# A change to a kernel

A Trainium2 kernel in raw Bass for eight cores. Each change is traced through the code before it is run; then its result is given, and at the end why.

## The inputs

From the reference program:

~~~python
D_MODEL = 1024
BATCH = 4
SEQ = 4096
DEPTH = 1
CHUNK = 64
Q_BLOCK = 128
HEAD_DIM = 64
ROPE_THETA = 10000.0
EPS = 1e-6
N_DIFF_HEADS = 4
DIFF_V_DIM = 2 * HEAD_DIM
DIFF_QK = N_DIFF_HEADS * 2 * HEAD_DIM
DIFF_V = N_DIFF_HEADS * DIFF_V_DIM
N_FOX_HEADS = 8
FOX_W = N_FOX_HEADS * HEAD_DIM
MIX_W = DIFF_V + FOX_W
PROJ_WIDTHS = (DIFF_QK, DIFF_QK, DIFF_V, FOX_W, FOX_W, FOX_W, N_FOX_HEADS)
D_IN = sum(PROJ_WIDTHS)
N_GROUPS = 4
EXPERTS_PER_GROUP = 4
N_EXPERTS = N_GROUPS * EXPERTS_PER_GROUP
TOP_K_IN_GROUP = 2
D_EXPERT = D_MODEL // 2
def setup_inputs(seed: int = 0) -> dict:
    key = jax.random.key(seed)
    ks = jax.random.split(key, 20)
    f32 = jnp.float32
    nrm = lambda k, shape, s: jax.random.normal(k, shape, f32) * s
    gain = lambda k, shape: 1.0 + 0.02 * jax.random.normal(k, shape, f32)
    return {
        "x": jax.random.normal(ks[0], (BATCH, SEQ, D_MODEL), f32),
        "norm_attn_g": gain(ks[1], (DEPTH, D_MODEL)),
        "w_in": nrm(ks[2], (DEPTH, D_MODEL, D_IN), D_MODEL ** -0.5),
        "b_forget": jax.random.uniform(ks[3], (DEPTH, N_FOX_HEADS), f32, 1.0, 4.0),
        "lambda_q1": nrm(ks[4], (DEPTH, HEAD_DIM), 0.1),
        "lambda_k1": nrm(ks[5], (DEPTH, HEAD_DIM), 0.1),
        "lambda_q2": nrm(ks[6], (DEPTH, HEAD_DIM), 0.1),
        "lambda_k2": nrm(ks[7], (DEPTH, HEAD_DIM), 0.1),
        "diff_norm_g": gain(ks[8], (DEPTH, DIFF_V_DIM)),
        "w_out": nrm(ks[9], (DEPTH, MIX_W, D_MODEL), MIX_W ** -0.5),
        "norm_ffn_g": gain(ks[10], (DEPTH, D_MODEL)),
        "router_group_w": nrm(ks[11], (DEPTH, D_MODEL, N_GROUPS), D_MODEL ** -0.5),
        "router_group_b": nrm(ks[12], (DEPTH, N_GROUPS), 0.01),
        "router_expert_w": nrm(ks[13], (DEPTH, D_MODEL, N_EXPERTS), D_MODEL ** -0.5),
        "router_expert_b": nrm(ks[14], (DEPTH, N_EXPERTS), 0.01),
        "w_gate": nrm(ks[15], (DEPTH, N_EXPERTS, D_MODEL, D_EXPERT), D_MODEL ** -0.5),
        "w_up": nrm(ks[16], (DEPTH, N_EXPERTS, D_MODEL, D_EXPERT), D_MODEL ** -0.5),
        "w_down": nrm(ks[17], (DEPTH, N_EXPERTS, D_EXPERT, D_MODEL), D_EXPERT ** -0.5),
        "norm_final_g": gain(ks[18], (D_MODEL,)),
    }
~~~

## The kernel

This version passes the check below. Parts that the changes do not touch are left out, as marked.

~~~python
import numpy as np
import ml_dtypes
from contextlib import ExitStack
import concourse.bass as bass
import concourse.mybir as mybir
from concourse.bass_utils import run_bass_kernel_spmd
F32 = mybir.dt.float32
BF16 = mybir.dt.bfloat16
I32 = mybir.dt.int32
AF = mybir.ActivationFunctionType
ALU = mybir.AluOpType
AX = mybir.AxisListType
EPS = 1e-6
LAM_INIT = 0.8 - 0.6 * 1.0
NEXP = 16
CAP = 512
NSLOT = NEXP * CAP
# ... lines 18 to 46 left out
def build():
# ... lines 48 to 52 left out
    w_in = din("w_in", [1024, 3080])
# ... lines 54 to 75 left out
    wg_d = din("wg", [16, 1024, 512])
    wu_d = din("wu", [16, 1024, 512])
    wd_d = din("wd", [16, 512, 1024])
# ... lines 79 to 84 left out
    with ExitStack() as es:
        uniq = [0]
        def sb(sc, name, shape, dt):
            uniq[0] += 1
            return sc.enter_context(nc.sbuf_tensor("s%d_%s" % (uniq[0], name), list(shape), dt))
        def sem(sc, name):
            uniq[0] += 1
            return sc.enter_context(nc.semaphore("m%d_%s" % (uniq[0], name)))
# ... lines 93 to 107 left out
        def w_cols(ap):
            return ap.rearrange("(c p) n -> p c n", p=128)
# ... lines 110 to 187 left out
        with ExitStack() as pa:
# ... lines 189 to 197 left out
            with ExitStack() as sw:
# ... lines 199 to 229 left out
                with nc.Block() as block:
# ... lines 231 to 247 left out
                    def _(e):
# ... lines 249 to 252 left out
                        for blk in range(NBLK):
                            if blk + 2 < NBLK:
                                sweep_act(e, t, blk + 2)
                            if blk < 8:
                                for tt in range(4):
                                    n = blk * 4 + tt
                                    e.wait_ge(v_done, n + 1)
                                    e.activation(out=Vd[:, n, :, 0:128],
                                                 in_=banks[6 + tt % 2][:].rearrange("p (h d) -> p h d", h=4),
                                                 func=AF.Copy).then_inc(v_kept, 1)
                    @block.vector
                    def _(e):
# ... lines 265 to 281 left out
                        for blk in range(NBLK):
                            if blk + 2 < NBLK:
                                sweep_dve(e, t, blk + 2, hT_free)
                            b2 = blk % 2
                            e.wait_ge(trig_in[b2], 32 * (blk // 2 + 1))
                            for h in range(4):
# ... lines 288 to 292 left out
                                e.tensor_tensor(out=t1[k % 2][:], in0=banks[ba][:], in1=ct[b2][:], op=ALU.mult).then_inc(turned_by, 1)
                                e.wait_ge(projected, 2 * k + 2)
                                e.tensor_tensor(out=t2[k % 2][:], in0=banks[bb][:], in1=sn[b2][:], op=ALU.mult).then_inc(turned_by, 1)
                    @block.gpsimd
                    def _(e):
                        e.dma_start(out=wA[:], in_=w_cols(w_in[:, 512:1024])).then_inc(wA_in, 16)
                        e.dma_start(out=wB[:], in_=w_cols(wks_d)).then_inc(wB_in, 16)
                        e.dma_start(out=wC[:], in_=w_cols(w_in[:, 1024:1536])).then_inc(wC_in, 16)
                        for blk in range(NBLK):
                            if blk == 8:
                                e.wait_ge(projected, 64)
                                e.dma_start(out=wA[:], in_=w_cols(w_in[:, 0:512])).then_inc(wA_in, 16)
                                e.dma_start(out=wB[:], in_=w_cols(wqs_d)).then_inc(wB_in, 16)
# ... lines 306 to 527 left out
        with ExitStack() as pb:
# ... lines 529 to 541 left out
            with ExitStack() as sw:
# ... lines 543 to 565 left out
                with nc.Block() as block:
# ... lines 567 to 576 left out
                    def _(e):
                        e.dma_start(out=wA[:], in_=w_cols(w_in[:, 2048:2560])).then_inc(wA_in, 16)
                        e.dma_start(out=wB[:], in_=w_cols(w_in[:, 2560:3072])).then_inc(wB_in, 16)
                        e.dma_start(out=wF[:], in_=w_cols(w_in[:, 3072:3080])).then_inc(wF_in, 16)
                        e.wait_ge(projected, 32)
                        e.dma_start(out=wA[:], in_=w_cols(w_in[:, 1536:2048])).then_inc(wA_in, 16)
                    @block.scalar
                    def _(e):
                        sweep_act(e, t, 0)
                        sweep_act(e, t, 1)
                        for blk in range(NBLK):
                            if blk + 2 < NBLK:
                                sweep_act(e, t, blk + 2)
                            for hp in range(4):
# ... lines 591 to 594 left out
                                e.activation(out=dst, in_=banks[2 + k % 3][:], func=AF.Copy,
# ... lines 596 to 832 left out
        with ExitStack() as pc:
# ... lines 834 to 841 left out
            with ExitStack() as c1:
# ... lines 843 to 903 left out
                with nc.Block() as block:
                    @block.sync
                    def _(e):
                        e.dma_start(out=rw32[:], in_=w_cols(rw_d)).then_inc(const_in, 16)
# ... lines 908 to 918 left out
                    def _(e):
# ... lines 920 to 926 left out
                        for tk in range(16):
                            for k in range(2):
# ... lines 929 to 933 left out
                                e.activation(out=hmT32[tk % 2][:, 4 * k:4 * k + 4, :], in_=banks[bk][:].rearrange("p (c t) -> p c t", c=4),
                                             func=AF.Copy).then_inc(hm_kept, 1)
# ... lines 936 to 940 left out
                    def _(e):
                        e.dma_start(out=wo[:], in_=w_cols(w_out)).then_inc(wo_in, 16)
# ... lines 943 to 1002 left out
                        e.wait_ge(rt_step, 10)
                        e.scalar_tensor_tensor(out=EL2[:], in0=oh1[:], scalar=-1e30, in1=EL[:], op0=ALU.mult, op1=ALU.add).then_inc(rt_step, 1)
                        e.wait_ge(rt_step, 11)
                        e.tensor_reduce(out=m2[:], in_=EL2[:], axis=AX.X, op=ALU.max).then_inc(rt_step, 1)
                        e.wait_ge(rt_step, 12)
                        e.tensor_tensor(out=oh2[:], in0=EL2[:], in1=bc3(m2, 16), op=ALU.is_equal).then_inc(rt_step, 1)
                        e.wait_ge(rt_step, 13)
                        e.tensor_tensor(out=dd[:], in0=m2[:], in1=m1[:], op=ALU.subtract).then_inc(rt_step, 1)
                        e.wait_ge(rt_exp, 2)
                        e.tensor_scalar(out=w1[:], in0=dd[:], scalar1=1.0, scalar2=None, op0=ALU.add).then_inc(rt_step, 1)
                        e.wait_ge(rt_step, 15)
                        e.reciprocal(out=w1[:], in_=w1[:]).then_inc(rt_step, 1)
                        e.wait_ge(rt_step, 16)
                        e.tensor_tensor(out=w1[:], in0=w1[:], in1=gw[:], op=ALU.mult).then_inc(rt_step, 1)
                        e.wait_ge(rt_step, 17)
                        e.tensor_tensor(out=w2[:], in0=dd[:], in1=w1[:], op=ALU.mult).then_inc(rt_step, 1)
                        e.tensor_copy(out=w12[:, 0, :], in_=w1[:]).then_inc(rt_step, 1)
                        e.tensor_tensor(out=Mb[:], in0=oh1[:], in1=oh2[:], op=ALU.add).then_inc(rt_step, 1)
                        e.wait_ge(rt_step, 18)
                        e.tensor_copy(out=w12[:, 1, :], in_=w2[:]).then_inc(rt_step, 1)
                        e.wait_ge(ranked, 2)
                        e.tensor_reduce(out=cmax[:], in_=banks[1][:, 0:16], axis=AX.X, op=ALU.max).then_inc(rt_step, 1)
                        e.wait_ge(rt_step, 22)
                        e.tensor_scalar(out=cmax[:], in0=cmax[:], scalar1=OVF_AT, scalar2=None, op0=ALU.is_gt).then_inc(rt_step, 1)
                        e.wait_ge(rt_step, 23)
                        e.tensor_copy(out=ovf[:], in_=cmax[:]).then_inc(rt_step, 1)
                        rank = banks[0][:, 0:256].rearrange("p (a b) -> p a b", a=16)
                        e.tensor_tensor(out=slotf[:], in0=rank, in1=ebase[:], op=ALU.add).then_inc(rt_step, 1)
                        e.wait_ge(rt_step, 25)
                        e.tensor_tensor(out=okf[:], in0=slotf[:], in1=ebase[:], op=ALU.subtract).then_inc(rt_step, 1)
                        e.wait_ge(rt_step, 26)
                        e.tensor_scalar(out=okf[:], in0=okf[:], scalar1=float(CAP), scalar2=1.0e6, op0=ALU.is_ge, op1=ALU.mult).then_inc(rt_step, 1)
                        e.wait_ge(rt_step, 27)
                        e.tensor_tensor(out=slotf[:], in0=slotf[:], in1=okf[:], op=ALU.add).then_inc(rt_step, 1)
                        e.wait_ge(rt_step, 28)
                        e.tensor_tensor(out=okf[:], in0=slotf[:], in1=oh1[:], op=ALU.mult).then_inc(rt_step, 1)
                        e.wait_ge(rt_step, 29)
                        e.tensor_reduce(out=posf[:, 0, :], in_=okf[:], axis=AX.X, op=ALU.add).then_inc(rt_step, 1)
                        e.wait_ge(rt_step, 30)
                        e.tensor_tensor(out=okf[:], in0=slotf[:], in1=oh2[:], op=ALU.mult).then_inc(rt_step, 1)
                        e.wait_ge(rt_step, 31)
                        e.tensor_reduce(out=posf[:, 1, :], in_=okf[:], axis=AX.X, op=ALU.add).then_inc(rt_step, 1)
                        e.wait_ge(rt_step, 32)
                        e.tensor_copy(out=pos[:], in_=posf[:]).then_inc(pos_ok, 1)
                        e.tensor_tensor(out=oh1[:], in0=oh1[:], in1=bc3(w1, 16), op=ALU.mult).then_inc(rt_step, 1)
                        e.tensor_tensor(out=oh2[:], in0=oh2[:], in1=bc3(w2, 16), op=ALU.mult).then_inc(rt_step, 1)
                        e.wait_ge(rt_step, 34)
                        e.tensor_tensor(out=comb[:], in0=oh1[:], in1=oh2[:], op=ALU.add)
                    @block.tensor
                    def _(e):
                        e.wait_ge(wo_in, 16)
                        for tk in range(16):
                            for hf in range(2):
                                if tk >= 1:
                                    e.wait_ge(x2_ok, 2 * tk - 1 + hf)
                                mm_group(e, banks[hf][:], [(OT[:, c, tk * 128:(tk + 1) * 128], wo[:, c, hf * 512:(hf + 1) * 512]) for c in range(8)]
                                         ).then_inc(out_done, 1)
                        e.wait_ge(const_in, 16 * 7)
                        for tk in range(16):
                            e.wait_ge(hm_ok, tk + 1)
                            for k in range(2):
                                bk = 2 + 2 * (tk % 2) + k
                                if tk >= 2:
                                    e.wait_ge(hm_kept, 2 * (tk - 2) + k + 1)
                                for c in range(4 * k, 4 * k + 4):
                                    last = e.transpose(out=banks[bk][:, (c % 4) * 128:(c % 4 + 1) * 128],
                                                       in_=hm32[tk % 2][:, c * 128:(c + 1) * 128], identity=identf[:])
                                last.then_inc(hm_turned, 1)
                            e.wait_ge(hm_kept, 2 * tk + 2)
                            if tk >= 2:
                                e.wait_ge(logit_ok, tk - 1)
                            mm_group(e, banks[6 + tk % 2][:, 0:20], [(hmT32[tk % 2][:, c, :], rw32[:, c, :]) for c in range(8)]
                                     ).then_inc(routed, 1)
                        e.wait_ge(rt_step, STEP_MB)
                        for tk in range(16):
                            last = mm_group(e, banks[0][:, tk * 16:(tk + 1) * 16],
                                            [(onesb[:], Mb[:, tp, :]) for tp in range(tk)] + [(ustrict[:], Mb[:, tk, :])])
                        last.then_inc(ranked, 1)
                        mm_group(e, banks[1][:, 0:16], [(onesb[:], Mb[:, tp, :]) for tp in range(16)]).then_inc(ranked, 1)
            with ExitStack() as c2:
# ... lines 1083 to 1089 stand in the diff
                xgT = [sb(c2, "xgT%d" % i, [128, 8, CAP], BF16) for i in range(2)]
                ysb = [sb(c2, "ysb%d" % i, [128, 1024], F32) for i in range(2)]
                ygl = []
                for wb in wgb + wub + wdb:
# ... lines 1094 to 1140 stand in the diff
                    if gq >= 2:
                        e.wait_ge(s["silued"], gq - 1)
                    mm_group(e, banks[bg][:], [(wgb[b2][:, c, ft * 128:(ft + 1) * 128], rhs_of(c)) for c in range(8)]).then_inc(s["gated"], 1)
                    if gq >= 2:
                        e.wait_ge(s["acted"], gq - 1)
                    mm_group(e, banks[bu][:], [(wub[b2][:, c, ft * 128:(ft + 1) * 128], rhs_of(c)) for c in range(8)]).then_inc(s["gated"], 1)
                def act_silu(e, s, gq):
                    e.wait_ge(s["gated"], 2 * gq + 1)
                    if gq >= 2:
                        e.wait_ge(s["acted"], gq - 1)
                    e.activation(out=sg[gq % 2][:], in_=banks[0 if gq % 2 == 0 else 2][:], func=AF.Silu).then_inc(s["silued"], 1)
                def dve_gate(e, s, b2, ft, gq):
                    e.wait_ge(s["silued"], gq + 1)
                    e.wait_ge(s["gated"], 2 * gq + 2)
                    e.tensor_tensor(out=aT[b2][:, ft, :], in0=sg[gq % 2][:], in1=banks[1 if gq % 2 == 0 else 3][:],
                                    op=ALU.mult).then_inc(s["acted"], 1)
                sp = sems_moe("s_")
                xg_in = [sem(c2, "xg_in%d" % i) for i in range(4)]
                xg_turned = sem(c2, "xg_turned")
                xgT_ok = sem(c2, "xgT_ok")
                ys_out = [sem(c2, "ys_out%d" % i) for i in range(2)]
                yg_in = [sem(c2, "yg_in%d" % i) for i in range(NY)]
                yg_used = sem(c2, "yg_used")
# ... lines 1164 to 1172 stand in the diff
                            if q >= 4:
                                e.wait_ge(xg_turned, q - 3)
                            e.dma_start(out=xg[q % 4][:], in_=xs_d[q * 128:(q + 1) * 128, :]).then_inc(xg_in[q % 4], 16)
                    fetch(0)
                    for ex in range(NEXP):
                        if ex + 1 < NEXP:
                            fetch(ex + 1)
                        for j in range(NJ):
                            y = ex * NJ + j
# ... lines 1182 to 1187 stand in the diff
                    e.wait_ge(sp["downed"], 8 * NEXP)
                    for i in range(32):
                        if i >= NY:
                            e.wait_ge(yg_used, 2 * (i - NY + 1))
                        e.indirect_dma_start(out=ygl[i % NY], out_offset=None, in_=ys_d[:, :],
# ... lines 1193 to 1212 stand in the diff
                            q = ex * NJ + j
                            e.wait_ge(xg_turned, q + 1)
                            if ex >= 2:
                                e.wait_ge(sp["gated"], 8 * (ex - 1))
# ... lines 1217 to 1230 stand in the diff
                            y = ex * NJ + j
                            e.wait_ge(sp["downed"], 2 * y + 1)
# ... lines 1233 to 1240 stand in the diff
                        if i % 2 == 1:
                            e.wait_ge(yg_used, 2 * i)
                        for hf in range(2):
                            e.scalar_tensor_tensor(out=x2[:, tk, hf * 512:(hf + 1) * 512], in0=ygl[i % NY][:, hf * 512:(hf + 1) * 512],
                                                   scalar=w12[:, i % 2, tk:tk + 1], in1=x2[:, tk, hf * 512:(hf + 1) * 512],
                                                   op0=ALU.mult, op1=ALU.add).then_inc(yg_used, 1)
                def sparse_pe(e):
                    def turn(ex):
                        for j in range(NJ):
                            q = ex * NJ + j
                            e.wait_ge(xg_in[q % 4], 16 * (q // 4 + 1))
                            if q >= 2:
                                e.wait_ge(xgT_ok, q - 1)
                            pTv = banks[6 + q % 2][:].bitcast(BF16)
                            for c in range(8):
                                last = e.transpose(out=pTv[:, c * 128:(c + 1) * 128], in_=xg[q % 4][:, c * 128:(c + 1) * 128], identity=identb[:])
                            last.then_inc(xg_turned, 1)
                    turn(0)
# ... lines 1259 to 1273 stand in the diff
                                if y >= 1:
# ... lines 1275 to 1293 stand in the diff
                                gq = (ex * 4 + tb) * 4 + ft
                                if tb >= 1 or ex >= 2:
                                    e.wait_ge(de["downed"], 8 * ((ex * 4 + tb) if tb else (ex - 1) * 4))
                                dve_gate(e, de, ex % 2, ft, gq)
                            for tt in range(4):
                                tk = tb * 4 + tt
                                for hf in range(2):
                                    y = ((ex * 4 + tb) * 4 + tt) * 2 + hf
                                    e.wait_ge(de["downed"], y + 1)
                                    if ex >= 1:
                                        e.wait_ge(y_added, y - 31)
# ... lines 1305 to 1319 stand in the diff
                            for tt in range(4):
                                for hf in range(2):
                                    y = ((ex * 4 + tb) * 4 + tt) * 2 + hf
                                    if y >= 4:
                                        e.wait_ge(y_added, y - 3)
                                    mm_group(e, banks[4 + y % 4][:], [(aT[b2][:, ft, tt * 128:(tt + 1) * 128], wdb[b2][:, ft, hf * 512:(hf + 1) * 512])
                                                                      for ft in range(4)]).then_inc(de["downed"], 1)
                with nc.Block() as block:
                    @block.sync
                    def _(e):
                        e.reg_load(br_sp, ovf[0:1, 0:1])
                        with e.If_eq(br_sp, 0):
# ... lines 1332 to 1338 stand in the diff
                        e.reg_load(br_act, ovf[0:1, 0:1])
                        with e.If_eq(br_act, 0):
                            sparse_act(e)
                            e.nop()
                        with e.Else():
                            dense_act(e)
                            e.nop()
                    @block.vector
                    def _(e):
                        e.reg_load(br_dve, ovf[0:1, 0:1])
                        with e.If_eq(br_dve, 0):
                            sparse_dve(e)
                            e.nop()
                        with e.Else():
                            dense_dve(e)
                            e.nop()
                    @block.gpsimd
                    def _(e):
                        e.reg_load(br_pool, ovf[0:1, 0:1])
                        with e.If_eq(br_pool, 0):
# ... lines 1359 to 1364 stand in the diff
                        e.reg_load(br_pe, ovf[0:1, 0:1])
                        with e.If_eq(br_pe, 0):
                            sparse_pe(e)
                            e.nop()
                        with e.Else():
                            dense_pe(e)
                            e.nop()
            with ExitStack() as c3:
                gbn = sb(c3, "gbn", [128, 1024], F32)
                ob = [sb(c3, "ob%d" % i, [128, 1024], F32) for i in range(2)]
                g_in = sem(c3, "g_in")
                squared = sem(c3, "squared")
                rooted = sem(c3, "rooted")
                rs_ok = sem(c3, "rs_ok")
                ob_ok = sem(c3, "ob_ok")
                stored = [sem(c3, "stored%d" % i) for i in range(2)]
                with nc.Block() as block:
                    @block.sync
                    def _(e):
                        e.dma_start(out=gbn[:], in_=g_fin.broadcast_to([128, 1024])).then_inc(g_in, 16)
                        for tk in range(16):
                            e.wait_ge(ob_ok, tk + 1)
                            e.dma_start(out=out[tk * 128:(tk + 1) * 128, :], in_=ob[tk % 2][:]).then_inc(stored[tk % 2], 16)
                        e.wait_ge(stored[0], 16 * 8)
                        e.wait_ge(stored[1], 16 * 8)
                    @block.scalar
                    def _(e):
                        for tk in range(16):
                            if tk >= 1:
                                e.wait_ge(squared, tk)
                            e.activation(out=junk[:], in_=x2[:, tk, :], func=AF.Square, accum_out=ssc[:, tk:tk + 1]).then_inc(squared, 1)
                        e.wait_ge(squared, 16)
                        e.activation(out=ssc[:], in_=ssc[:], func=AF.Sqrt, scale=1.0 / 1024, bias=EPS).then_inc(rooted, 1)
                    @block.vector
                    def _(e):
                        e.wait_ge(rooted, 1)
                        e.reciprocal(out=ssc[:], in_=ssc[:]).then_inc(rs_ok, 1)
                        e.wait_ge(rs_ok, 1)
                        e.wait_ge(g_in, 16)
                        for tk in range(16):
                            if tk >= 2:
                                e.wait_ge(stored[tk % 2], 16 * (tk // 2))
                            e.scalar_tensor_tensor(out=ob[tk % 2][:], in0=x2[:, tk, :], scalar=ssc[:, tk:tk + 1], in1=gbn[:],
                                                   op0=ALU.mult, op1=ALU.mult).then_inc(ob_ok, 1)
    return nc
def _const_tables():
    f32 = np.float32
    inv_freq = (f32(1.0) / (f32(10000.0) ** (np.arange(0, 64, 2, dtype=f32) / f32(64)))).astype(f32)
    pos = np.arange(4096, dtype=f32)
    ang = (pos[:, None] * inv_freq[None, :]).astype(f32)
    cos = np.cos(ang).astype(f32)
    sin = np.sin(ang).astype(f32)
    r = np.arange(128)
    dh = r % 64
    cosT = cos[:, dh % 32].T.copy()
    sgn = np.where(dh < 32, -1.0, 1.0).astype(f32)
    sinT = (sin[:, dh % 32].T * sgn[:, None]).astype(f32)
    return cosT, sinT
def _masks(hf):
    k = np.arange(128)[:, None, None]
    r = np.arange(4)[None, :, None]
    q = np.arange(256)[None, None, :]
    md = np.zeros((128, 2, 4, 256), np.float32)
    mf = np.zeros((128, 2, 4, 256), np.float32)
    for par in range(2):
        if par == 0:
            kb = r
            j = 0 if hf == 0 else 1
        else:
            kb = 4 + r
            j = 3 if hf == 0 else 2
        s = kb * 128 + k
        t = j * 256 + q
        mf[:, par] = np.where(s <= t, 3e38, 0.0)
        md[:, par] = np.where((s // 64) <= (t // 64), 3e38, 0.0)
    return (md.reshape(128, 2, 1024).astype(ml_dtypes.bfloat16),
            mf.reshape(128, 2, 1024).astype(ml_dtypes.bfloat16))
def own_tokens(hf):
    return np.concatenate([np.arange(j * 256, (j + 1) * 256) for j in own_qtiles(hf)])
def prep(inputs):
    f32 = np.float32
    x = np.asarray(inputs["x"], f32)
    w_in = np.ascontiguousarray(np.asarray(inputs["w_in"], f32)[0])
# ... lines 1448 to 1450 left out
    common = {
        "w_in": w_in,
        "wqs": swap_cols(w_in[:, 0:512]),
        "wks": swap_cols(w_in[:, 512:1024]),
# ... lines 1455 to 1505 left out
~~~

## The check

Each version is built for the chip and then run in the instruction-level simulator with its race detector on. The run must end, and the outputs must be finite and agree with the reference within bounds. A version can fail by a data race, a semaphore race, a deadlock, NaN or inf, wrong values, a read of memory that it has not written, or a refusal by the build. The simulator fills memory that was never written with NaN and refuses most reads of bytes that still belong to an earlier tile. The race detector takes semaphore waits and drains, with what follows from them, as order. Queue order serves between TensorE's matmuls and transposes, except in the row-tile case below; on another engine it does not order a compute instruction's write after an earlier compute instruction's read, whatever the distance. It also counts as data races, when nothing orders them, two engines on one PSUM bank and 32-partition quadrant, reads included; two matmuls from different row tiles of one tiling mode into one bank and quadrant; and two Pool instructions in which different Q7 cores both read or both write the same 16 partitions, the cores being counted from each operand's start partition. A wait on an engine's compute instruction covers its earlier compute instructions. Most reads of SBUF or PSUM bytes last written under another tensor's name are refused, padding included.

## Change 1, to the kernel above

~~~diff
--- before.py
+++ after.py
@@ -1083,7 +1083,6 @@
                 wgb = [sb(c2, "wgb%d" % i, [128, 8, 512], BF16) for i in range(2)]
                 wub = [sb(c2, "wub%d" % i, [128, 8, 512], BF16) for i in range(2)]
                 wdb = [sb(c2, "wdb%d" % i, [128, 4, 1024], BF16) for i in range(2)]
-                stg = [sb(c2, "stg%d" % i, [128, 1024], F32) for i in range(3)]
                 aT = [sb(c2, "aT%d" % i, [128, 4, 512], BF16) for i in range(2)]
                 sg = [sb(c2, "sg%d" % i, [128, 512], F32) for i in range(2)]
                 xg = [sb(c2, "xg%d" % i, [128, 1024], BF16) for i in range(4)]
@@ -1094,47 +1093,17 @@
                     v = wb[:].rearrange("p a b -> p (a b)").bitcast(F32)
                     ygl += [v[:, 0:1024], v[:, 1024:2048]]
                 NY = len(ygl)
-                def piece_src(ex, k):
-                    if k < 8:
-                        w = wg_d if k < 4 else wu_d
-                        return w[ex, (k % 4) * 256:(k % 4 + 1) * 256, :].rearrange("(c p) n -> p c n", p=128)
-                    return wd_d[ex, (k - 8) * 128:(k - 7) * 128, :]
-                def piece_stage(ex, k):
-                    s = stg[(ex * 12 + k) % 3][:]
-                    return s.rearrange("p (c n) -> p c n", c=2) if k < 8 else s
-                def piece_dst(ex, k):
-                    if k < 8:
-                        w = wgb if k < 4 else wub
-                        return w[ex % 2][:, 2 * (k % 4):2 * (k % 4) + 2, :]
-                    return wdb[ex % 2][:, k - 8, :]
-                CAST_AT = {"ft0": (0, 1), "ft1": (2,), "ft2": (3, 4), "ft3": (5,), "j0": (6, 7), "j1": (8,), "j2": (9, 10, 11), "j3": ()}
-                ALL12 = tuple(range(12))
                 def sems_moe(pfx):
-                    s = {n: sem(c2, pfx + n) for n in ("cast_v", "cast_a", "gated", "silued", "acted", "downed", "y_v", "y_a")}
-                    s["w_in"] = [sem(c2, pfx + "w_in%d" % i) for i in range(3)]
-                    return s
-                def sp_weights(e, s, ex):
-                    for k in ALL12:
-                        q = ex * 12 + k
-                        if q >= 3:
-                            e.wait_ge(s["cast_v"] if (q - 3) % 2 == 0 else s["cast_a"], (q - 3) // 2 + 1)
-                        e.dma_start(out=piece_stage(ex, k), in_=piece_src(ex, k)).then_inc(s["w_in"][q % 3], 16)
-                def cast_v(e, s, ex, ks, gu_each, dn_each):
-                    for k in ks:
-                        if k % 2 == 0:
-                            q = ex * 12 + k
-                            e.wait_ge(s["w_in"][q % 3], 16 * (q // 3 + 1))
-                            if ex >= 2:
-                                e.wait_ge(s["gated"] if k < 8 else s["downed"], (gu_each if k < 8 else dn_each) * (ex - 1))
-                            e.tensor_copy(out=piece_dst(ex, k), in_=piece_stage(ex, k)).then_inc(s["cast_v"], 1)
-                def cast_a(e, s, ex, ks, gu_each, dn_each):
-                    for k in ks:
-                        if k % 2 == 1:
-                            q = ex * 12 + k
-                            e.wait_ge(s["w_in"][q % 3], 16 * (q // 3 + 1))
-                            if ex >= 2:
-                                e.wait_ge(s["gated"] if k < 8 else s["downed"], (gu_each if k < 8 else dn_each) * (ex - 1))
-                            e.activation(out=piece_dst(ex, k), in_=piece_stage(ex, k), func=AF.Copy).then_inc(s["cast_a"], 1)
+                    return {n: sem(c2, pfx + n) for n in ("wg_in", "wu_in", "wd_in", "gated", "silued", "acted", "downed", "y_v", "y_a")}
+                def pool_weights(e, s, ex, gu_each, dn_each):
+                    b2 = ex % 2
+                    if ex >= 2:
+                        e.wait_ge(s["gated"], gu_each * (ex - 1))
+                    e.dma_start(out=wgb[b2][:], in_=w_cols(wg_d[ex])).then_inc(s["wg_in"], 16)
+                    e.dma_start(out=wub[b2][:], in_=w_cols(wu_d[ex])).then_inc(s["wu_in"], 16)
+                    if ex >= 2:
+                        e.wait_ge(s["downed"], dn_each * (ex - 1))
+                    e.dma_start(out=wdb[b2][:], in_=w_cols(wd_d[ex])).then_inc(s["wd_in"], 16)
                 def pe_gate_up(e, s, ex, ft, gq, rhs_of):
                     b2 = ex % 2
                     bg, bu = (0, 1) if gq % 2 == 0 else (2, 3)
@@ -1164,9 +1133,6 @@
                 de = sems_moe("d_")
                 y_added = sem(c2, "y_added")
                 def sparse_sp(e):
-                    for ex in range(NEXP):
-                        sp_weights(e, sp, ex)
-                def sparse_pool(e):
                     def fetch(ex):
                         for j in range(NJ):
                             q = ex * NJ + j
@@ -1182,6 +1148,9 @@
                             e.wait_ge(sp["y_v"], y + 1)
                             e.wait_ge(sp["y_a"], y + 1)
                             e.dma_start(out=ys_d[y * 128:(y + 1) * 128, :], in_=ysb[y % 2][:]).then_inc(ys_out[y % 2], 16)
+                def sparse_pool(e):
+                    for ex in range(NEXP):
+                        pool_weights(e, sp, ex, 8, 8)
                     e.reg_mov(bcreg, NSLOT - 1)
                     e.wait_ge(ys_out[0], 16 * NEXP * NJ // 2)
                     e.wait_ge(ys_out[1], 16 * NEXP * NJ // 2)
@@ -1193,20 +1162,15 @@
                                              in_offset=bass.IndirectOffsetOnAxis(ap=pos[:, i % 2, i // 2:i // 2 + 1], axis=0),
                                              bounds_check=bcreg, oob_is_err=False).then_inc(yg_in[i % NY], 16)
                 def sparse_act(e):
-                    cast_a(e, sp, 0, ALL12, 8, 8)
                     for ex in range(NEXP):
                         for ft in range(4):
                             act_silu(e, sp, ex * 4 + ft)
-                            if ex + 1 < NEXP:
-                                cast_a(e, sp, ex + 1, CAST_AT["ft%d" % ft], 8, 8)
                         for j in range(NJ):
                             y = ex * NJ + j
                             e.wait_ge(sp["downed"], 2 * y + 2)
                             if y >= 2:
                                 e.wait_ge(ys_out[y % 2], 16 * (y // 2))
                             e.activation(out=ysb[y % 2][:, 512:1024], in_=banks[5][:], func=AF.Copy).then_inc(sp["y_a"], 1)
-                            if ex + 1 < NEXP:
-                                cast_a(e, sp, ex + 1, CAST_AT["j%d" % j], 8, 8)
                 def sparse_dve(e):
                     def keep_xgT(ex):
                         for j in range(NJ):
@@ -1217,14 +1181,11 @@
                             e.tensor_copy(out=xgT[ex % 2][:, :, j * 128:(j + 1) * 128],
                                           in_=banks[6 + q % 2][:].bitcast(BF16).rearrange("p (c t) -> p c t", c=8)).then_inc(xgT_ok, 1)
                     keep_xgT(0)
-                    cast_v(e, sp, 0, ALL12, 8, 8)
                     for ex in range(NEXP):
                         for ft in range(4):
                             if ex >= 2:
                                 e.wait_ge(sp["downed"], 8 * (ex - 1))
                             dve_gate(e, sp, ex % 2, ft, ex * 4 + ft)
-                            if ex + 1 < NEXP:
-                                cast_v(e, sp, ex + 1, CAST_AT["ft%d" % ft], 8, 8)
                         if ex + 1 < NEXP:
                             keep_xgT(ex + 1)
                         for j in range(NJ):
@@ -1233,8 +1194,6 @@
                             if y >= 2:
                                 e.wait_ge(ys_out[y % 2], 16 * (y // 2))
                             e.tensor_copy(out=ysb[y % 2][:, 0:512], in_=banks[4][:]).then_inc(sp["y_v"], 1)
-                            if ex + 1 < NEXP:
-                                cast_v(e, sp, ex + 1, CAST_AT["j%d" % j], 8, 8)
                     for i in range(32):
                         tk = i // 2
                         e.wait_ge(yg_in[i % NY], 16 * (i // NY + 1))
@@ -1259,15 +1218,14 @@
                     for ex in range(NEXP):
                         b2 = ex % 2
                         e.wait_ge(xgT_ok, 4 * ex + 4)
-                        e.wait_ge(sp["cast_v"], 6 * ex + 4)
-                        e.wait_ge(sp["cast_a"], 6 * ex + 4)
+                        e.wait_ge(sp["wg_in"], 16 * (ex + 1))
+                        e.wait_ge(sp["wu_in"], 16 * (ex + 1))
                         for ft in range(4):
                             pe_gate_up(e, sp, ex, ft, ex * 4 + ft, lambda c: xgT[b2][:, c, :])
                         if ex + 1 < NEXP:
                             turn(ex + 1)
                         e.wait_ge(sp["acted"], 4 * ex + 4)
-                        e.wait_ge(sp["cast_v"], 6 * ex + 6)
-                        e.wait_ge(sp["cast_a"], 6 * ex + 6)
+                        e.wait_ge(sp["wd_in"], 16 * (ex + 1))
                         for j in range(NJ):
                             y = ex * NJ + j
                             for hf in range(2):
@@ -1275,19 +1233,15 @@
                                     e.wait_ge(sp["y_a"] if hf else sp["y_v"], y)
                                 mm_group(e, banks[4 + hf][:], [(aT[b2][:, ft, j * 128:(j + 1) * 128], wdb[b2][:, ft, hf * 512:(hf + 1) * 512])
                                                                for ft in range(4)]).then_inc(sp["downed"], 1)
-                def dense_sp(e):
+                def dense_pool(e):
                     for ex in range(NEXP):
-                        sp_weights(e, de, ex)
+                        pool_weights(e, de, ex, 32, 32)
                 def dense_act(e):
-                    cast_a(e, de, 0, ALL12, 32, 32)
                     for ex in range(NEXP):
                         for tb in range(4):
                             for ft in range(4):
                                 act_silu(e, de, (ex * 4 + tb) * 4 + ft)
-                            if tb == 0 and ex + 1 < NEXP:
-                                cast_a(e, de, ex + 1, ALL12, 32, 32)
                 def dense_dve(e):
-                    cast_v(e, de, 0, ALL12, 32, 32)
                     for ex in range(NEXP):
                         for tb in range(4):
                             for ft in range(4):
@@ -1305,15 +1259,14 @@
                                     e.scalar_tensor_tensor(out=x2[:, tk, hf * 512:(hf + 1) * 512], in0=banks[4 + y % 4][:],
                                                            scalar=comb[:, tk, ex:ex + 1], in1=x2[:, tk, hf * 512:(hf + 1) * 512],
                                                            op0=ALU.mult, op1=ALU.add).then_inc(y_added, 1)
-                            if tb == 0 and ex + 1 < NEXP:
-                                cast_v(e, de, ex + 1, ALL12, 32, 32)
                 def dense_pe(e):
                     for ex in range(NEXP):
                         b2 = ex % 2
                         for tb in range(4):
                             if tb == 0:
-                                e.wait_ge(de["cast_v"], 6 * ex + 6)
-                                e.wait_ge(de["cast_a"], 6 * ex + 6)
+                                e.wait_ge(de["wg_in"], 16 * (ex + 1))
+                                e.wait_ge(de["wu_in"], 16 * (ex + 1))
+                                e.wait_ge(de["wd_in"], 16 * (ex + 1))
                             for ft in range(4):
                                 pe_gate_up(e, de, ex, ft, (ex * 4 + tb) * 4 + ft, lambda c: hmT[:, c, tb * 512:(tb + 1) * 512])
                             e.wait_ge(de["acted"], (ex * 4 + tb) * 4 + 4)
@@ -1332,7 +1285,6 @@
                             sparse_sp(e)
                             e.nop()
                         with e.Else():
-                            dense_sp(e)
                             e.nop()
                     @block.scalar
                     def _(e):
@@ -1359,6 +1311,7 @@
                             sparse_pool(e)
                             e.nop()
                         with e.Else():
+                            dense_pool(e)
                             e.nop()
                     @block.tensor
                     def _(e):
~~~

### Trace

1. The hunks, in order.
- Hunk 1 removes `stg`, three [128,1024] F32 tiles, 12 KiB per partition.
- Hunk 2 removes the piece helpers, `sp_weights`, `cast_v` and `cast_a`. `sems_moe` now gives nine plain semaphores, among them `wg_in`, `wu_in` and `wd_in`, in place of three `w_in` semaphores and two cast counts. `pool_weights` loads `wgb[b2]`, `wub[b2]` and `wdb[b2]` whole from F32 DRAM.
- Hunks 3 and 4 move `fetch` and the `ys_d` stores from the Pool queue to SP. Pool now issues the weights and then the gathers.
- Hunks 5 to 7 remove the casts from the scalar and vector branches.
- Hunk 8 makes sparse PE wait on `wg_in`, `wu_in` and `wd_in` at `16 * (ex + 1)`.
- Hunks 9 and 10 do the same for the dense branch, with counts 32 and 32.
- The last two hunks swap `dense_sp` for `dense_pool` in the branches.

2. Shapes. `wg_d[ex]` is [1024,512], and `w_cols` makes it [128,8,512], which equals `wgb[b2][:]`. `wd_d[ex]` is [512,1024], giving [128,4,1024], which equals `wdb[b2][:]`. Chunk c holds rows c*128+p. The old `piece_src` for k=1 took rows 256..511 into chunks 2 and 3, so the mapping is the same. Values and bounds agree.

3. Is a casting load legal here? Source F32 and destination BF16 make it a cast. The Trainium skill's page "DMA: Bandwidth & Descriptors" ties a cast during DMA to the GpSimd queue. `pool_weights` is called only from `sparse_pool` and `dense_pool`, under `@block.gpsimd`, so this is legal.

4. Are the transfers moved to SP free of casts? `ysb` is F32, and `ys_d` is later gathered into the F32 view `ygl`; `xg` is BF16. The declarations of `xs_d` and `ys_d` are not printed, so this cannot be settled from the lines. Nothing printed makes either one a cast.

5. Reuse of the weight buffers. For ex=2, Pool waits `gated` at 8*(2-1)=8. `pe_gate_up` increments `gated` twice per ft over four ft, so 8 means every gate and up matmul of expert 0 has finished. `wgb[0]` and `wub[0]` are then free. `downed` at 8 is 4 j times 2 hf, the last read of `wdb[0]`. For ex=15 the counts are 112 and 112, which end expert 13. In the dense branch there are 4 tb times 8 = 32 per expert for each. The reads before each overwrite are covered.

6. Waits that went with the casts. The casts also gave `cast_v` and `cast_a` as PE's evidence that weights had landed; the new waits are meant to replace that. `dve_gate`, `act_silu` and `keep_xgT` keep their own waits on `gated`, `silued`, `acted` and `xg_turned`. `aT` reuse keeps `sp["downed"], 8 * (ex - 1)`. No activation or vector op loses a needed wait.

7. Deadlock on the new queues? On Pool, ex=0 and ex=1 are issued with no wait. ex=2 needs `gated` 8, for which PE needs only expert 0's weights and `xgT`, and `silued` and `acted` of expert 0. SP issues `fetch(0)`, then `fetch(1)`. Its q=4 waits for `xg_turned` 1, which `turn(0)` gives before any gate matmul. At `ex`, SP fetches ex+1, waiting on turns of expert ex that PE performs before that expert's gating, and then stores y. Stores wait on `y_v` and `y_a`, which come from PE's own progress. Pool's gathers wait on `ys_out`, now incremented by SP, after all weights are issued. No cycle appears.

8. Do the weight semaphores identify which load has landed? Pool runs `pool_weights(e, sp, 0, 8, 8)` and then `pool_weights(e, sp, 1, 8, 8)`. Both guards are `if ex >= 2`, so the six DMAs go out back to back. Both `wgb[0]` and `wgb[1]` loads do `.then_inc(s["wg_in"], 16)` on one semaphore. PE's first wait is `e.wait_ge(sp["wg_in"], 16)`.

9. Can 16 come from a mixture? Each DMA posts one increment per SDMA engine, and the engines finish independently. If eight engines have finished both loads and eight neither, the count is 16 while half of `wgb[0]` is missing. Being on one queue does not help: the same DMA page warns that two DMAs in flight sharing a semaphore let the wait pass before the earlier one has landed, since a later DMA's engine increments fill the count, and it asks for one semaphore per in-flight slot. No line between the two issues makes Pool wait for `wg_in` 16.

10. Later trips. For ex=2 the load follows `gated` 8, while ex=1's load may still be in flight; PE waits for 32 with both outstanding, and ex=2's increments can help meet it. The last pair, 14 and 15, behaves the same. `wu_in` and `wd_in` have the same pattern, and so has the dense branch. By contrast `xg_in[q % 4]`, `ys_out[y % 2]` and the removed `w_in[q % 3]` each have a single load outstanding per semaphore, and the second `wA` load of the earlier phase is issued only after `projected` shows that the first was consumed.

11. Remaining places. `ygl` views lie over the weight tiles. The gathers start after `downed` 8*NEXP = 128, and every weight load was awaited before that count, apart from the ambiguity of step 9. Removing `stg` shrinks space; `aT`, `sg` and `xg` are each written under their own names before they are read.

12. Weighing. The shared weight semaphore is met at expert 0, as soon as PE waits on `wg_in` with two loads outstanding, and it does not depend on routing. A stale read of `wgb[0]` would be its consequence and needs a particular timing, whereas the ambiguous wait is present on every schedule. The unseen dtype of `xs_d` is a lesser risk. The forecast is a semaphore race on `wg_in`.

Verdict before the run: it fails with a semaphore race (chance of passing: 7 in 100).

### Result

The version failed with a semaphore race.

~~~text
SemaphoreRace: PE (I-27643) waits for semaphore $230 m299_d_wg_in >= 16, which can be met by Pool (I-25054) (incremented it to 16) and also by Pool (I-25057) (incremented it to 32): on hardware the wait may pass after either.
~~~

## Trying a fix

Step 9 of the trace already found this fault. Semaphore $230, `wg_in`, awaited at 16 for expert 0, gains 16 from I-25054 (`wgb[0]`) and 32 from I-25057 (`wgb[1]`), with nothing between them. `wu_in`, `wd_in` and the dense branch share the slip; per-buffer semaphores, with exact totals, mend all.

~~~diff
--- before.py
+++ after.py
@@ -1095,14 +1095,17 @@
                 NY = len(ygl)
                 def sems_moe(pfx):
-                    return {n: sem(c2, pfx + n) for n in ("wg_in", "wu_in", "wd_in", "gated", "silued", "acted", "downed", "y_v", "y_a")}
+                    s = {n: sem(c2, pfx + n) for n in ("gated", "silued", "acted", "downed", "y_v", "y_a")}
+                    s["gu_in"] = [sem(c2, pfx + "gu_in%d" % i) for i in range(2)]
+                    s["wd_in"] = [sem(c2, pfx + "wd_in%d" % i) for i in range(2)]
+                    return s
                 def pool_weights(e, s, ex, gu_each, dn_each):
                     b2 = ex % 2
                     if ex >= 2:
                         e.wait_ge(s["gated"], gu_each * (ex - 1))
-                    e.dma_start(out=wgb[b2][:], in_=w_cols(wg_d[ex])).then_inc(s["wg_in"], 16)
-                    e.dma_start(out=wub[b2][:], in_=w_cols(wu_d[ex])).then_inc(s["wu_in"], 16)
+                    e.dma_start(out=wgb[b2][:], in_=w_cols(wg_d[ex])).then_inc(s["gu_in"][b2], 16)
+                    e.dma_start(out=wub[b2][:], in_=w_cols(wu_d[ex])).then_inc(s["gu_in"][b2], 16)
                     if ex >= 2:
                         e.wait_ge(s["downed"], dn_each * (ex - 1))
-                    e.dma_start(out=wdb[b2][:], in_=w_cols(wd_d[ex])).then_inc(s["wd_in"], 16)
+                    e.dma_start(out=wdb[b2][:], in_=w_cols(wd_d[ex])).then_inc(s["wd_in"][b2], 16)
                 def pe_gate_up(e, s, ex, ft, gq, rhs_of):
                     b2 = ex % 2
@@ -1219,6 +1222,5 @@
                         b2 = ex % 2
                         e.wait_ge(xgT_ok, 4 * ex + 4)
-                        e.wait_ge(sp["wg_in"], 16 * (ex + 1))
-                        e.wait_ge(sp["wu_in"], 16 * (ex + 1))
+                        e.wait_ge(sp["gu_in"][b2], 32 * (ex // 2 + 1))
                         for ft in range(4):
                             pe_gate_up(e, sp, ex, ft, ex * 4 + ft, lambda c: xgT[b2][:, c, :])
@@ -1226,5 +1228,5 @@
                             turn(ex + 1)
                         e.wait_ge(sp["acted"], 4 * ex + 4)
-                        e.wait_ge(sp["wd_in"], 16 * (ex + 1))
+                        e.wait_ge(sp["wd_in"][b2], 16 * (ex // 2 + 1))
                         for j in range(NJ):
                             y = ex * NJ + j
@@ -1265,7 +1267,6 @@
                         for tb in range(4):
                             if tb == 0:
-                                e.wait_ge(de["wg_in"], 16 * (ex + 1))
-                                e.wait_ge(de["wu_in"], 16 * (ex + 1))
-                                e.wait_ge(de["wd_in"], 16 * (ex + 1))
+                                e.wait_ge(de["gu_in"][b2], 32 * (ex // 2 + 1))
+                                e.wait_ge(de["wd_in"][b2], 16 * (ex // 2 + 1))
                             for ft in range(4):
                                 pe_gate_up(e, de, ex, ft, (ex * 4 + tb) * 4 + ft, lambda c: hmT[:, c, tb * 512:(tb + 1) * 512])
~~~

Each gate/up wait counts both loads of its buffer in full; the next pair on that semaphore follows `gated`, hence the wait. `wd_in` is protected likewise by `downed`. Each `sems_moe` call makes 10 semaphores, against 11 before the change, so the semaphore total should fit. The main remaining risk is a second fault in the transfers moved to SP, whose DRAM declarations and earlier writers are not printed; it weighs little. Chance of passing: 88 in 100.

The patched version passed the check.

The run confirms that the patch cures the fault; it was not run on a chip. "the dense branch share the slip" reads as if the report were sparse, but the semaphore is `m299_d_wg_in`, the dense one, and the sparse branch is the twin. "32 from I-25057" is the total reached: that load adds 16 and brings the count to 32. No wait kind is lost: PE already awaited gate and up together. The report names instructions of the dense branch, and nothing printed shows whether a run took the sparse branch, so the sparse hunks are not proven alone.

## Why change 1 failed

The deciding rule is from the Trainium skill's page "DMA: Bandwidth & Descriptors": each of the up to 16 engines that a DMA uses posts +1 independently, so while two DMAs share a semaphore in flight, a count short of the full total of both proves neither complete. Before the change, three `w_in` semaphores each had one staged load outstanding, since `sp_weights` waited for the cast of load q-3 first. On hardware the result could be wrong: PE may multiply with partly loaded `wgb[0]` (not run).

The trace in hindsight. Steps 8 and 9 decided it and hold. Their quotes are from the sparse side, `sp["wg_in"]`; the report names the dense twin, which step 10 covers with "so has the dense branch". The counts recheck: 8*(15-1)=112 ends expert 13, and 128 is `8 * NEXP`. Step 4 left the dtypes of `xs_d` and `ys_d` open because the declarations are not printed; the patched version keeps those transfers on SP, so the build accepts them. The same pass met no deadlock, but nothing printed shows whether that run took the sparse branch, which step 7 traces.

To carry over. When staged loads become direct DMAs into double buffers, check whether two loads can be in flight on one semaphore; if they can, a wait for less than their full total proves neither. Either give each buffer its own semaphore and count, or have the issuing queue wait for the first load before it issues the second. Loads that are awaited together, as the patch awaits gate and up at 32 per pair, may share one semaphore when the wait counts all of them and later loads on it are ordered after that wait.
